# A change to a kernel

A Trainium2 kernel in raw Bass. Each change is traced through the code before it is run; then its result is given, and at the end why.

## The inputs

From the reference program:

~~~python
D_MODEL = 1024
BATCH = 1
SEQ = 256
DEPTH = 2
N_BRANCH = 4
MIX_W = D_MODEL // N_BRANCH
HEAD_DIM = 64
CONV_A_K = 31
NA_HEADS = MIX_W // HEAD_DIM
NA_ROWS = 8
NA_COLS = 16
GRID_W = 64
DIL_HEADS = MIX_W // HEAD_DIM
DIL_PAIRS = ((128, 1), (512, 4), (2048, 16))
SWA_Q_HEADS = MIX_W // HEAD_DIM
SWA_KV_HEADS = SWA_Q_HEADS // 2
SWA_WINDOW = 128
Q_BLOCK = 128
ROPE_THETA = 500000.0
ROPE_DIMS = HEAD_DIM // 4
D_FF = 2816
FFN_CONV_K = 3
EPS = 1e-6
NEG_INF = -1e30
IN_SIZES = (
    N_BRANCH * D_MODEL,
    2 * MIX_W,
    3 * NA_HEADS * HEAD_DIM,
    3 * DIL_HEADS * HEAD_DIM,
    SWA_Q_HEADS * HEAD_DIM,
    2 * SWA_KV_HEADS * HEAD_DIM,
)
N_IN = sum(IN_SIZES)
IN_SPLITS = [int(s) for s in np.cumsum(IN_SIZES)[:-1]]
CTX_LEN = 256
N_MOD = 9
D_MIX = 1024
F_GROUPS = 4
F_GROUP_DIM = 64
F_W = F_GROUPS * F_GROUP_DIM
CONV_HEADS = 4
CONV_HEAD_DIM = 64
CONV_W = CONV_HEADS * CONV_HEAD_DIM
CONV_K = 3
MLA_HEADS = 8
QK_NOPE = 64
QK_ROPE = 32
V_DIM = 64
OFF_F = 0
def setup_inputs(seed=0):
    out = dict(first_inputs(seed))
    for name, value in second_inputs(seed + 1).items():
        if name != "x":
            out[name + "_2"] = value
    return out
def setup_inputs(seed=0):
    import zlib
    import numpy as np
    out = dict(_drawn_inputs(seed))
    spreads = {}
    factors = {'g_mix': 3.826,
     'gate_b': 8.0,
     'a_conv_b': 5.487,
     'a_ln_g': 4.441,
     'a_ln_b': 8.0,
     'na_qn': 8.0,
     'na_kn': 8.0,
     'na_rpb': 3.624,
     'dil_qn': 8.0,
     'dil_kn': 8.0,
     'swa_qn': 8.0,
     'swa_kn': 8.0,
     'swa_sink': 8.0,
     'g_ffn': 2.687,
     'ffn_conv_b': 5.36,
     'ctx_2': 5.291,
     'ffn1_norm_2': 8.0,
     'mix_norm_2': 7.998,
     'q_norm_2': 64.0,
     'w_uq_2': 2.941,
     'kv_norm_2': 64.0,
     'ffn2_norm_2': 64.0,
     'final_norm_2': 8.162}
    for name, (base, spread) in spreads.items():
        noise = np.random.default_rng([zlib.crc32(name.encode()), seed]).standard_normal(out[name].shape)
        drawn = base * np.exp(spread * noise) if base else spread * noise
        out[name] = __import__('jax').numpy.asarray(drawn.astype(out[name].dtype))
    for name, factor in factors.items():
        out[name] = (out[name] * factor).astype(out[name].dtype)
    return out
~~~

## The kernel

This version passes the check below. Parts that the changes do not touch are left out, as marked.

~~~python
from contextlib import ExitStack
import numpy as np
import concourse.bass as bass
from concourse import mybir
ALU = mybir.AluOpType
ACT = mybir.ActivationFunctionType
F32 = mybir.dt.float32
F32R = mybir.dt.float32r
AX_X = mybir.AxisListType.X
P = 128
DEPTH = 2
D = 1024
DC = D // P
# ... lines 14 to 27 left out
N_MOD = 9
# ... lines 29 to 31 left out
MOD_UNITS = N_MOD * D // 256
MOD_HALF = MOD_UNITS // 2
MOD_AHEAD = 24
MOD_GROUP = MOD_UNITS // 3
MOD_TWICE = (2, 4, 6, 8)
UNIT = 2048
RAW = 4
# ... lines 39 to 41 left out
def table_arrays():
    t = {}
# ... lines 44 to 50 stand in the diff
    cos, sin, rot = np.ones((DH, SEQ)), np.zeros((DH, SEQ)), np.zeros((DH, DH))
    for i in range(8):
        cos[i] = cos[i + 8] = np.cos(ang[:, i])
        sin[i] = sin[i + 8] = np.sin(ang[:, i])
        rot[i + 8, i] = -1.0
        rot[i, i + 8] = 1.0
    t["cos1"], t["sin1"], t["rot1"] = np.tile(cos, (2, 1)), np.tile(sin, (2, 1)), np.kron(np.eye(2), rot)
    q = (np.arange(2)[None, :, None] * P + np.arange(P)[:, None, None])
    k = np.arange(SEQ)[None, None, :]
# ... lines 60 to 62 left out
    t["dil_bias"] = np.where(count > 0, 0.0, NEG).reshape(P, -1)
    t["swa_bias"] = np.where(abs(d) <= 128, 0.0, NEG).reshape(P, -1)
    w = np.arange(P)[:, None] % GRID_W
# ... lines 66 to 71 left out
    for axis, at in enumerate((pos // GRID_W, pos % GRID_W)):
        ang = (at.astype(np.float32)[None, :] * inv[:, None]).astype(np.float32).astype(np.float64)
        for half in range(2):
            r = slice(axis * 16 + half * 8, axis * 16 + half * 8 + 8)
            cos[r], sin[r] = np.cos(ang), np.sin(ang)
# ... lines 77 to 79 left out
    t["cos2"], t["sin2"], t["rot2"] = np.tile(cos, (4, 1)), np.tile(sin, (4, 1)), np.kron(np.eye(4), rot)
    a = 2 * np.pi * np.outer(np.arange(64), np.arange(64)) / 64
    t["dft_d"] = np.concatenate([np.kron(np.eye(2), np.cos(a)), np.kron(np.eye(2), np.sin(a))], 1) / 8
    a = 2 * np.pi * (np.outer(np.arange(SEQ), np.arange(SEQ)) % SEQ) / SEQ
    t["dft_c"] = (np.cos(a) / 16).reshape(2, P, SEQ).transpose(1, 0, 2).reshape(P, -1)
    t["dft_s"] = (-np.sin(a) / 16).reshape(2, P, SEQ).transpose(1, 0, 2).reshape(P, -1)
    at, where = 0, {}
    for name, v in t.items():
# ... lines 88 to 94 stand in the diff
    def __init__(self, name, n, shape, tiles, parts, split=True):
        self.name, self.n, self.shape, self.tiles, self.split = name, n, shape, tiles, split
        self.parts = [(lambda d: d, parts)] if callable(parts) else parts
        self.el = int(np.prod(shape))
        assert self.el <= UNIT
        self.s0 = self.t0 = None
        self.mods = {}
        self.loads = len(self.parts)
def plan_stream(A):
# ... lines 104 to 107 left out
    mod = [Phase(f"2.{l}.mod", MOD_UNITS, (DC, 256), 0, mod_cols(A["w_mod_2"][l]), split=False) for l in range(DEPTH)]
# ... lines 109 to 116 left out
        for name, first in (("naq", OFF_NA), ("nak", OFF_NA + 256), ("nav", OFF_NA + 512),
                            ("dilq", OFF_DIL), ("dilk", OFF_DIL + 256), ("dilv", OFF_DIL + 512)):
# ... lines 119 to 139 left out
        for name, first, width, tiles in (("q01", 1024, 256, 2), ("q2", 1280, 128, 1), ("kv", 1408, 256, 2)):
# ... lines 141 to 156 left out
    given = mod_order()
# ... lines 158 to 172 left out
        p.after = q
    ph[-1].after = None
    return ph, mod, order
def mod_order():
    given, u = {}, 0
    for l in range(DEPTH):
        for kind, k, gate in slots_block1():
# ... lines 180 to 188 left out
def mods_block2(l):
    if l == 0:
        return [[2 * k, 2 * k + 1] for k in range(MOD_AHEAD // 2)]
    return [[MOD_AHEAD + 2 * k, MOD_AHEAD + 2 * k + 1] for k in range(4)] + [[MOD_AHEAD + 8 + k] for k in range(4)]
def mods_block1(l, k):
    first = l * MOD_HALF + k + sum(1 for e in MOD_TWICE if e < k)
    return list(range(first, first + (2 if k in MOD_TWICE else 1)))
# ... lines 196 to 199 left out
def steps(eng, n, head=0):
# ... lines 201 to 214 left out
def build(nc, A, out, tables, where):
# ... lines 216 to 245 left out
    for r in rows:
        done, n = 0, r.shape[0]
# ... lines 248 to 256 left out
    with ExitStack() as ctx:
        def sem(name):
            return ctx.enter_context(nc.semaphore(name))
        def psum(name, shape):
            return ctx.enter_context(nc.psum_tensor(name, shape, F32))
        def sb_in(scope):
            return lambda name, shape, dt=F32: scope.enter_context(nc.sbuf_tensor(name, shape, dt))
        sb = sb_in(ctx)
        raw = sb("raw", [P, RAW, UNIT])
        whi = sb("whi", [P, 2, UNIT], F32R)
        wlo = sb("wlo", [P, 2, UNIT], F32R)
        x = sb("x", [P, DC, SEQ])
        sq = sb("sq", [P, 2, 512])
        root = sb("root", [P, 512])
        rstd = sb("rstd", [P, 512])
        few = sb("few", [P, 16])
# ... lines 273 to 283 stand in the diff
        peak = sb("peak", [P, 2, 2])
        npeak = sb("npeak", [P, 2, 2])
        psm = sb("psm", [P, 2, 2])
        esink = sb("esink", [P, 2, 2])
        rsum = sb("rsum", [P, 2, 2])
        sink = sb("sink", [P, DEPTH, 4])
        peak2 = sb("peak2", [P, 2, 4])
        npeak2 = sb("npeak2", [P, 2, 4])
        psm2 = sb("psm2", [P, 2, 4])
        rsum2 = sb("rsum2", [P, 2, 4])
        def tab(tile, names, name):
            first = where[names[0]][0]
            a, n = where[name]
            return tile[:, a - first:a - first + n]
# ... lines 298 to 362 left out
        stat = psum("stat", [P, 512])
        op_ = psum("op", [P, 512])
        acc, sp_, (ptp, rotp) = ([b[:, i * 512:(i + 1) * 512] for i in range(2)] for b in (acc2, sp2, turns))
# ... lines 366 to 372 stand in the diff
        def pcol_at(key, off, j, i):
            if i is None:
                return pcol(key, off + j)
            return par[:, bass.ds(i * 4 + (column[key] + off + j), 1)]
        s_raw = [sem(f"s_raw{r}") for r in range(RAW)]
# ... lines 378 to 382 left out
        s_shared = sem("s_shared")
# ... lines 384 to 432 left out
        s_cx = sem("s_cx")
        s_pad2 = sem("s_pad2")
# ... lines 435 to 442 stand in the diff
        s_f1e = sem("s_f1e")
        s_f2 = sem("s_f2")
# ... lines 445 to 507 left out
        def pairs_block2(last):
            out_ = []
            def score(h, q0, k0, n):
                r, rr = slice(DH * (h % 2), DH * (h % 2) + DH), slice(ROPE * (h % 4), ROPE * (h % 4) + ROPE)
                return [(qn[r, h // 2, q0:q0 + P], kn[r, h // 2, k0:k0 + n]),
                        (qrope[rr, h // 4, q0:q0 + P], krope[rr, k0:k0 + n])]
            for seg in range(1 if last else 2):
                for i in range(MLA_H // 2):
                    for tiles in (((0,), (1,)) if seg == 0 else ((0, 1),)):
                        q0 = seg * SEQ + P * tiles[0]
                        w = P * len(tiles)
                        out_.append(dict(
                            tiles=len(tiles),
                            scores=[[score(2 * i + e, seg * SEQ + P * t, seg * SEQ, 512 // len(tiles)) for t in tiles]
                                    for e in range(2)],
                            v=[[v2[:, 2 * seg + kt, VD * (2 * i + e):VD * (2 * i + e) + VD] for kt in range(512 // w)]
                               for e in range(2)],
                            w=w, hi=h2_hi[:, 4 + i, q0:q0 + w], lo=h2_lo[:, 4 + i, q0:q0 + w]))
            return out_
        def score_banks(b):
            return (sp2, acc2)[b % 2]
        slots1 = slots_block1()
# ... lines 530 to 535 left out
        def c2_done(l):
            return sum(2 * (1 if m == DEPTH - 1 else 2) for m in range(l + 1))
        plain_total = 8 * DEPTH + DC
        def norm_mod(l, i, nseg):
            return norm_x(nseg, None, h2_hi, h2_lo,
                          bias=lambda c, s: mods[:, l, 3 * i * DC + c, s:s + 1],
                          gain_of=lambda c, s: mod_gs[:, l, i, c, s:s + 1], split=l == DEPTH - 1 and i == 1)
# ... lines 543 to 548 left out
            return (sp_ if ring == 4 and j % 2 else acc)[(ph.t0 + ph.tiles * j + m) % 2]
        def down_bank(ph, j):
            pairs = (acc, sp_) if ph.name[0] == "1" else (sp_, acc)
# ... lines 552 to 559 stand in the diff
        @block.sync
        def _(sp):
            def load(ph, j, g, unit):
                dst = raw[:, g % RAW, 0:ph.el]
                dst = dst.rearrange("p (c n) -> p c n", c=ph.shape[0])
                for where_to, src in ph.parts:
                    sp.dma_start(where_to(dst), src(unit)).then_inc(s_raw[g % RAW], 16)
            def slot_free(g):
                if g < RAW:
                    return
                p, j = order[g - RAW]
                if p.split:
                    sp.wait_ge(s_lo, p.s0 + j + 1)
                else:
                    sp.wait_ge(s_modmm, mod_at(p, j) + 1)
            for ph in phases:
                head = ph.n if any(ph.mods.values()) else 0
                if head == 0 and ph.n > 2 * RAW:
                    for p, j in (order[g - RAW] for g in ph.g[0:RAW]):
                        if not p.split:
                            sp.wait_ge(s_modmm, mod_at(p, j) + 1)
                for j, i in steps(sp, ph.n, head):
                    if i is None:
                        slot_free(ph.g[j])
                        load(ph, j, ph.g[j], j)
                        for l, u in ph.mods[j]:
                            mod = mod_phases[l]
                            slot_free(mod.g[u])
                            load(mod, u, mod.g[u], u)
                    else:
                        sp.wait_ge(s_lo, sp.snap(i * 4 + (ph.s0 + j - RAW + 1)))
# ... lines 591 to 595 left out
        def _(pool):
            pool.memset(eps[:], EPS).then_inc(s_eps, 1)
            pool.memset(cond[:, :, :], 0.0).then_inc(s_condzero, 1)
            for b, p0, take, c0, c1, src in pieces[1::2]:
                pool.dma_start(prow[p0:p0 + take, b, c0:c1], src).then_inc(s_prow_odd, 16)
            for l in range(DEPTH):
                pool.dma_start(sink[:, l, :], A["swa_sink"][l:l + 1, :].broadcast_to([P, 4])).then_inc(s_sink, 16)
            pool.wait_ge(s_turned, 4 + row_turns)
            a, n = where[BLOCK1[0]][0], t1.shape[1]
            pool.dma_start(t1[:, :], tables[:, a:a + n]).then_inc(s_tab1, 16)
            for l in range(DEPTH):
                if l:
                    pool.wait_ge(s_accfree, by_name[f"1.{l}.glu"].t0)
                    a, n = where[BLOCK1[0]][0], t1.shape[1]
                    pool.dma_start(t1[:, :], tables[:, a:a + n]).then_inc(s_tab1, 16)
# ... lines 611 to 622 left out
                for j in range(1, BRANCHES):
                    for m in range(0, DC, 4):
# ... lines 625 to 627 left out
                        pool.tensor_tensor(gates[:, m:m + 4, :], gates[:, m:m + 4, :], gates[:, DC * j + m:DC * j + m + 4, :],
                                           ALU.add).then_inc(s_mix, 1)
            pool.wait_ge(s_accfree, by_name[f"1.{DEPTH - 1}.up"].t0)
            pool.dma_start(cstage[:, :, :], A["ctx_2"][0].rearrange("(t p) d -> p t d", p=P)).then_inc(s_cx, 16)
            for l in range(DEPTH):
                pool.wait_ge(s_accfree, by_name[f"2.{l}.in"].t0)
                a, n = where[BLOCK2[0]][0], t2.shape[1]
                pool.dma_start(t2[:, :], tables[:, a:a + n]).then_inc(s_tab2, 16)
# ... lines 636 to 638 left out
        def _(pe):
# ... lines 640 to 648 left out
            def norm(spec):
                if len(spec["chunks"]) == DC:
                    w_ = spec["width"]
                    pe.wait_ge(s_sum, n("sum", DC - 1))
                    if n("norm"):
                        pe.wait_ge(s_flat, n("norm"))
                    if n("mod"):
                        pe.wait_ge(s_modout, n("mod"))
                    pe.matmul(stat[:, 0:w_], spec["mat"], rstd[:, 0:w_], start=True, stop=False)
                    pe.wait_ge(s_sq, n("sq", sum(len(parts) for parts in spec["chunks"])))
# ... lines 659 to 672 left out
            def unit(name, j, i, hi, lo, width, weights, c0=0, ring=2):
# ... lines 674 to 676 left out
                for m in range(ph.tiles):
# ... lines 678 to 688 left out
                    bank = bank_of(ph, j, m, ring)[:, 0:width]
# ... lines 690 to 695 left out
            def first_units(name, hi, lo, width, fresh):
                ph = by_name[name]
                pe.wait_ge(s_accfree, ph.t0)
                for step in range(DC + LAG):
                    if step < DC:
                        pe.wait_ge(s_hl, n("hl", fresh))
                    for e, k in ((0, step), (1, step - LAG)):
# ... lines 703 to 706 left out
                        for m in range(2):
                            bank = bank_of(ph, e, m, 4)[:, 0:width]
# ... lines 709 to 715 left out
            def down(name, hi, lo, width, c0, alo0):
                ph = by_name[name]
                for j in range(DC):
# ... lines 719 to 721 left out
                    bank = down_bank(ph, j)[:, 0:width]
# ... lines 723 to 730 left out
            def values(t, hi, lo, c0, nk, tok, wcols, slot, width):
                if t >= 2:
                    pe.wait_ge(s_accfree, t - 1)
                bank = acc[t % 2][:, 0:width]
# ... lines 735 to 742 left out
            def scores(a, job):
# ... lines 744 to 746 left out
                bank = sp_[b % 2]
# ... lines 748 to 788 left out
            def pair_turn(a, job):
# ... lines 790 to 792 left out
                for e in range(2):
                    for c in range(4):
                        dst = e * 512 + ((c % 2) * 2 + c // 2 if job["tiles"] == 2 else c) * P
                        ins = pe.transpose(turns[:, dst:dst + P], pr2[:, b % 2, e, c * P:(c + 1) * P], ident)
# ... lines 797 to 806 left out
                ins.then_inc(s_o, 1)
            def mod_unit(l, u):
# ... lines 809 to 828 stand in the diff
                turn([stage[:, t, (c + e) * P:(c + e + 1) * P] for e in range(2) for t in range(2)])
            norm(norm_x(1, ("g_mix", 0), h1_hi, h1_lo))
# ... lines 831 to 834 left out
            for l in range(DEPTH):
# ... lines 836 to 851 left out
                for k in range(DC):
                    bank, cols = acc[ph.t0 % 2][:, 0:SEQ], slice(k * 256, k * 256 + P)
# ... lines 854 to 866 left out
                for kind, k, gate in slots1:
                    if kind == "prep":
                        norm(norm_heads(l, k))
                    if kind == "mean":
                        pe.wait_ge(s_conv, 2 * l + 1)
                        pe.wait_ge(s_flat, n("norm"))
                        for c in range(2):
                            ins = pe.matmul(stat[:, 0:SEQ], ones, y1[:, c, :], start=(c == 0), stop=(c == 1))
                        ins.then_inc(s_mean, 1)
                    if kind == "var":
                        norm(norm_conv(l))
                    if kind == "head" and k < 12:
# ... lines 879 to 885 left out
                    if kind == "head":
                        mine = mods_block1(l, k)
# ... lines 888 to 901 stand in the diff
                        if n("rot"):
                            pe.wait_ge(s_roped, rope_done(l, k) - 1)
                        w = 512 if k < 5 else 256
                        pe.matmul(rotp[:, 0:w], tab(t1, BLOCK1, "rot1"), head_tiles(k), start=True, stop=True).then_inc(s_rot, 1)
# ... lines 906 to 912 stand in the diff
                for j in range(BRANCHES):
                    if j == 0:
# ... lines 915 to 933 left out
            for l in range(DEPTH):
                nm = f"2.{l}."
                last = l == DEPTH - 1
# ... lines 937 to 947 left out
                T = SEQ if last else 512
# ... lines 949 to 987 left out
                pe.matmul(rotp[:, 0:SEQ], tab(t2, BLOCK2, "rot2"), krope[:, 0:SEQ], start=True, stop=True).then_inc(s_rot, 1)
# ... lines 989 to 1010 left out
                for m in range(2):
                    ins = pe.matmul(rotp[:, m * SEQ:(m + 1) * SEQ], tab(t2, BLOCK2, "rot2"), qrope[:, m, 0:SEQ],
# ... lines 1013 to 1015 left out
                pairs, mine = pairs_block2(last), mods_block2(l)
                pe.wait_ge(s_roped, rope2_done(l, 1))
                pe.wait_ge(s_f1e, 2 * n("four"))
                pe.wait_ge(s_f2lo, n("four"))
# ... lines 1020 to 1043 stand in the diff
                for j, i in steps(pe, 4):
                    unit(nm + "out", j, i, h2_hi, h2_lo, T, plain(256))
                ffn(nm + "ffn2", 1 if last else 2, norm_mod(l, 2, 1 if last else 2))
# ... lines 1047 to 1051 left out
                for c in range(0, DC, 4):
                    turn([fin[:, c + e, t * P:(t + 1) * P] for e in range(4)])
        @block.scalar
# ... lines 1055 to 1061 stand in the diff
                return act.activation(out_, in_, ACT.Copy, **kw)
            def round_next(name, j, i):
                ph = by_name[name]
                to, e = next_unit(ph, j)
                if to is None:
                    return
                s, el, slot = ph.s0 + j + 1, to.el, to.g[e] % RAW
                act.wait_ge(s_raw[slot], at(to.landed[e], 0, i, 4 * ph.loads))
# ... lines 1070 to 1081 stand in the diff
                src = (ptp, op_)[k % 2]
                w = int(np.prod(dst.shape[1:]))
# ... lines 1084 to 1086 left out
                copy(dst, src).then_inc(s_turned, 1)
# ... lines 1088 to 1092 left out
            def round_second(ph, part):
                s, slot, half = ph.s0 + 1, ph.g[1] % RAW, ph.el // 2
                cols = slice(part * half, part * half + half)
# ... lines 1096 to 1099 left out
                copy(whi[:, s % 2, cols], raw[:, slot, cols]).then_inc((s_half, s_hi)[part], 1)
# ... lines 1101 to 1148 left out
            def round_norm(spec):
                for src, lo_, w, g_, b_, hi, lo in spec["jobs"]:
# ... lines 1151 to 1155 left out
                    if b_ is None:
                        copy(hi, v).then_inc(s_hh, 1)
# ... lines 1158 to 1194 left out
            def pair_turned(a, job):
# ... lines 1196 to 1199 left out
                copy(prt2[:, b % 2, :, :], turns[:, :].rearrange("p (e k) -> p e k", e=2)).then_inc(s_pts, 1)
            def pair_hi(a, job):
                b = n("job") + a
                act.wait_ge(s_o, b + 1)
                copy(job["hi"], op_[:, 0:job["w"]]).then_inc(s_ohi, 1)
            def attend(jobs, k):
                if 0 <= k - 1 < len(jobs):
# ... lines 1207 to 1210 left out
                    copy(jobs[k - 1]["prt"][:, b % 2, :], ptp[:, :]).then_inc(s_pts, 1)
                if 0 <= k - 2 < len(jobs):
# ... lines 1213 to 1216 left out
                    copy(job["hi"], op_[job["rows"], 0:w]).then_inc(s_ohi, 1)
# ... lines 1218 to 1220 left out
            copy(whi[:, 0, 0:phases[0].el], raw[:, 0, 0:phases[0].el]).then_inc(s_hi, 1)
# ... lines 1222 to 1228 left out
            for l in range(DEPTH):
# ... lines 1230 to 1239 left out
                for q_, name in enumerate(("naq", "nak", "nav", "dilq", "dilk", "dilv", "swq", "swkv")):
                    round_next(nm + name, 0, None)
                    ph = by_name[nm + name]
                    for m in range(ph.tiles):
# ... lines 1244 to 1247 left out
                        else:
                            first = {"naq": 0, "nak": 2, "dilq": 4, "dilk": 6, "swq": 8, "swkv": 10}[name]
                            dst = qk[:, first + m, :]
                        tile_out(ph.t0 + m, dst, P if name == "swkv" and m >= 1 else SEQ).then_inc(s_accfree, 1)
                if l == 0:
                    act.wait_ge(s_condzero, 1)
                    act.wait_ge(s_turned, 4 + row_turns)
                    for s, key in enumerate(("c", "c_ctx")):
                        a = column[key]
                        act.activation(cond[:, :, s:s + 1], par[:, a:a + DC].rearrange("p (c a) -> p c a", a=1),
                                       ACT.Silu).then_inc(s_cond, 1)
                jobs = jobs_block1(l)
                for kind, k, gate in slots1:
                    if kind == "prep":
# ... lines 1262 to 1264 left out
                    if kind == "var":
                        squares(norm_conv(l), [(s_conv, 2 * l + 2)])
                        take_root(norm_conv(l))
                    if kind == "head" and k == 0:
                        act.wait_ge(s_zb, l + 1)
                        act.activation(sg_conv, y1[:, :, :], ACT.Tanh, scale=0.5).then_inc(s_zt, 1)
                    if gate is not None:
# ... lines 1272 to 1279 stand in the diff
                            t = ph.t0 + 2 * gate + m
                            act.wait_ge(s_acc, t + 1)
                            act.activation(gates[:, 2 * gate + m, :], acc[t % 2][:, 0:SEQ], ACT.Tanh, scale=0.5,
                                           bias=pcol(("gate_b", l), 2 * gate + m)).then_inc(s_accfree, 1)
                    if kind == "head" and k == 1:
                        act.wait_ge(s_ya, l + 1)
# ... lines 1286 to 1293 stand in the diff
                for c in range(2):
                    act.wait_ge(s_mix, 6 * l + 5 + c)
                    copy(h1_hi[:, 4 * c:4 * c + 4, :], gates[:, 4 * c:4 * c + 4, :], scale=0.5).then_inc(s_mixhi, 1)
# ... lines 1297 to 1302 left out
                for j, i in steps(act, FC, 2):
# ... lines 1304 to 1307 left out
                    if j >= 2:
                        act.wait_ge(s_af, at(FC * l - 1, j, i))
                        dst = a1_hi[:, j - 2, :] if i is None else a1_hi[:, bass.ds(i * 4 + (j - 2), 1), :].rearrange("p a t -> p (a t)")
                        copy(dst, af1[:, j % 2, :]).then_inc(s_ahi, 1)
# ... lines 1312 to 1318 left out
                for j in (FC, FC + 1):
                    act.wait_ge(s_af, FC * l + j - 1)
                    copy(a1_hi[:, j - 2, :], af1[:, j % 2, :]).then_inc(s_ahi, 1)
# ... lines 1322 to 1336 left out
            for l in range(DEPTH):
                nm = f"2.{l}."
                last = l == DEPTH - 1
                def ffn(name, nseg, spec, mods_ready, after, after_ph):
                    act.wait_ge(s_mod, mods_ready)
                    round_norm(spec)
                    T = nseg * SEQ
# ... lines 1344 to 1364 left out
                T = SEQ if last else 512
# ... lines 1366 to 1368 left out
                for j in range(4):
# ... lines 1370 to 1372 left out
                    for m in range(2):
                        act.wait_ge(s_acc, ph.t0 + 2 * j + m + 1)
                        bank = bank_of(ph, j, m, 4)[:, 0:T]
                        if j == 2:
                            copy(u2[:, m, 0:nseg, 1:1 + SEQ], bank.rearrange("p (s t) -> p s t", s=nseg)).then_inc(s_accfree, 1)
                        else:
                            copy((fr, cb)[j][:, m, 0:T], bank).then_inc(s_accfree, 1)
# ... lines 1380 to 1395 left out
                for seg in range(nseg):
                    f = n("four", 1)
                    for ch in range(2):
# ... lines 1399 to 1401 left out
                        copy(fab[:, ch, :, :], sp_[ch][:, :].rearrange("p (a b) -> p a b", a=2)).then_inc(s_f1e, 1)
# ... lines 1403 to 1405 left out
                    copy(h2_hi[:, 0:2, seg * SEQ:(seg + 1) * SEQ], ptp[:, :].rearrange("p (a b) -> p a b", a=2))\
# ... lines 1407 to 1413 left out
                round_next(nm + "ukv", 0, None)
                ph = by_name[nm + "ukv"]
# ... lines 1416 to 1434 stand in the diff
                        act.wait_ge(s_c2, j)
                        copy(h2_hi[:, 2 + ch, seg * SEQ:(seg + 1) * SEQ], conv_out(j)).then_inc(s_c2hi, 1)
                n("job", len(pairs))
                ns = 1 if last else 2
# ... lines 1439 to 1441 left out
                if last:
# ... lines 1443 to 1453 left out
        def _(dve):
            n = Count()
            def settle():
                dve.drain()
            def rest_next(name, j, i):
                ph = by_name[name]
                to, e = next_unit(ph, j)
# ... lines 1461 to 1481 left out
            def add_square(spec, c):
                w_ = spec["width"]
                squared = n("sq", len(spec["chunks"][c]))
                if c < DC - 1:
# ... lines 1486 to 1490 left out
                    else:
                        dve.tensor_tensor(rstd[:, 0:w_], rstd[:, 0:w_], v, ALU.add).then_inc(s_sum, 1)
                n("chunk", 1)
            def flatten(spec):
# ... lines 1495 to 1499 left out
                dve.transpose(root[:, 0:w_], stat[:, 0:w_]).then_inc(s_flat, 1)
            def scale_norm(spec, flat=False):
# ... lines 1502 to 1508 left out
                dve.transpose(rstd[:, 0:w_], inv[:, 0:w_ // 32].rearrange("p (b r) -> p b r", r=1)
                              .broadcast_to([P, w_ // 32, 32])).then_inc(s_rstd, 1)
                settle()
                late = None
                def rest(job, k):
# ... lines 1514 to 1518 left out
                    else:
                        dve.scalar_tensor_tensor(lo, v, b_, f32(hi), ALU.add, ALU.subtract).then_inc(s_hl, 1)
                for job in spec["jobs"]:
# ... lines 1522 to 1532 left out
                    late = (job, k)
# ... lines 1534 to 1587 left out
            def pair_peaks(a, job):
# ... lines 1589 to 1592 left out
                settle()
                dve.tensor_scalar(npeak2[:, b % 2, 0:seg], peak2[:, b % 2, 0:seg], -MLA_SCALE, None, ALU.mult)\
                   .then_inc(s_peak, 1)
            def pair_normalise(a, job):
# ... lines 1597 to 1600 left out
                settle()
                for i in range(seg):
                    e, t = divmod(i, job["tiles"])
                    pr = pr2[:, b % 2, e, t * w:(t + 1) * w]
                    ins = dve.tensor_scalar(pr, pr, rsum2[:, b % 2, i:i + 1], None, ALU.mult)
                ins.then_inc(s_prob, 1)
            def pair_lo(a, job):
# ... lines 1608 to 1622 stand in the diff
                for s_i in groups:
                    a = column[(("ffn1_norm_2", "mix_norm_2", "ffn2_norm_2")[s_i], l)]
                    g_ = par[:, a:a + DC].rearrange("p (c a) -> p c a", a=1).broadcast_to([P, DC, 2])
                    dve.scalar_tensor_tensor(mod_gs[:, l, s_i, :, :], v[:, (3 * s_i + 1) * DC:(3 * s_i + 2) * DC, :], 1.0, g_,
                                             ALU.add, ALU.mult)
# ... lines 1628 to 1630 left out
                settle()
            dve.wait_ge(s_hi, 1)
            dve.tensor_tensor(wlo[:, 0, 0:phases[0].el], raw[:, 0, 0:phases[0].el], f32(whi[:, 0, 0:phases[0].el]),
# ... lines 1634 to 1642 left out
            for l in range(DEPTH):
# ... lines 1644 to 1670 left out
                for h in range(4):
                    dve.wait_ge(s_flip, 4 * l + h + 1)
                    dve.tensor_tensor(rpb[:, h, :].rearrange("p (b c) -> p b c", c=GRID_W),
                                      (sp_[0], sp_[1], ptp, op_)[h][:, :].rearrange("p (b c) -> p b c", c=GRID_W),
                                      mask, ALU.add).then_inc(s_rpbm, 1)
                jobs = jobs_block1(l)
                for kind, k, gate in slots1:
                    if kind == "prep":
                        scale_norm(norm_heads(l, k))
                    if kind == "mean":
                        dve.wait_ge(s_mean, l + 1)
                        for m in range(2):
                            ins = dve.scalar_tensor_tensor(y1[:, m, :], stat[:, 0:SEQ], -1.0 / 256, y1[:, m, :],
                                                           ALU.mult, ALU.add)
                        ins.then_inc(s_conv, 1)
                    if kind == "var":
                        scale_norm(norm_conv(l))
                        settle()
                        for m in range(2):
                            ins = dve.tensor_scalar(y1[:, m, :], y1[:, m, :], pcol(("a_ln_b", l), m), None, ALU.add)
                        ins.then_inc(s_zb, 1)
                    if kind == "head" and k == 0:
                        dve.wait_ge(s_zt, l + 1)
                        dve.scalar_tensor_tensor(y1[:, :, :], sg_conv, 1.0, y1[:, :, :], ALU.add, ALU.mult).then_inc(s_ya, 1)
                    if kind == "head" and k < 12:
                        peaks(k, jobs[k], True)
                    if kind == "head":
                        attend(jobs, k)
# ... lines 1699 to 1713 stand in the diff
                        if k >= 2:
                            c_, s_ = (tab(t1, BLOCK1, w).rearrange("p (a t) -> p a t", a=1).broadcast_to([P, tiles, SEQ])
                                      for w in ("cos1", "sin1"))
                            dve.wait_ge(s_rot, n("rot", 1))
                            rt = hf[:, 0, 0:tiles * SEQ].rearrange("p (a t) -> p a t", a=tiles)
                            dve.tensor_tensor(rt, rotp[:, 0:tiles * SEQ].rearrange("p (a t) -> p a t", a=tiles), s_, ALU.mult)
# ... lines 1720 to 1726 stand in the diff
                ph = by_name[nm + "branch"]
                for j in range(BRANCHES):
                    rest_next(nm + "branch", j, None)
                    for m in range(DC):
# ... lines 1731 to 1733 left out
                        dve.scalar_tensor_tensor(gate, gate, 1.0, bank_of(ph, j, m, 4)[:, 0:SEQ], ALU.add, ALU.mult).then_inc(s_accfree, 1)
                for c in range(2):
                    dve.wait_ge(s_mixhi, 2 * l + c + 1)
                    s = slice(4 * c, 4 * c + 4)
# ... lines 1738 to 1741 left out
                for j in range(4):
# ... lines 1743 to 1746 left out
                    for m in range(2):
                        t = ph.t0 + 2 * j + m
                        dve.wait_ge(s_acc, t + 1)
                        dve.tensor_tensor(x[:, 2 * j + m, :], acc[t % 2][:, 0:SEQ], x[:, 2 * j + m, :], ALU.add).then_inc(s_accfree, 1)
# ... lines 1751 to 1762 left out
                for j, i in steps(dve, FC, 2):
# ... lines 1764 to 1776 left out
                    for half, dst in enumerate((cg, cu)):
                        dve.scalar_tensor_tensor(dst[:, b, 0:SEQ - 1], bank_of(ph, j, half, 4)[:, 1:SEQ], wcol(2, half, j, i),
                                                 dst[:, b, 0:SEQ - 1], ALU.mult, ALU.add).then_inc(s_accfree, 1)
# ... lines 1780 to 1785 left out
                for h in range(2):
                    ph = by_name[nm + f"down{h}"]
                    spec = norm_mod(0, 0, 2) if l == DEPTH - 1 else norm_x(1, ("g_mix", l + 1), h1_hi, h1_lo)
                    for j, i in steps(dve, DC):
# ... lines 1790 to 1793 left out
                        dve.tensor_tensor(x[:, j, :], down_bank(ph, j)[:, 0:SEQ], x[:, j, :], ALU.add).then_inc(s_accfree, 1)
# ... lines 1795 to 1797 left out
            for l in range(DEPTH):
                nm = f"2.{l}."
                last = l == DEPTH - 1
# ... lines 1801 to 1807 left out
                def ffn(name, nseg, spec, s_i, after, after_ph):
                    scale_norm(spec)
                    T = nseg * SEQ
# ... lines 1811 to 1840 left out
                T = SEQ if last else 512
# ... lines 1842 to 1873 left out
                dve.tensor_tensor(kx, kx, hf[:, 0, 0:SEQ], ALU.add).then_inc(s_roped, 1)
# ... lines 1875 to 1885 left out
                dve.tensor_tensor(qx, qx, rt, ALU.add).then_inc(s_roped, 1)
# ... lines 1887 to 1889 left out
                def conv(seg, ch):
                    k = n("c2", 1)
                    y = conv_out(k)
                    settle()
                    for tap in range(3):
# ... lines 1895 to 1898 left out
                        else:
                            dve.scalar_tensor_tensor(y, u, w, y, ALU.mult, ALU.add)
                        settle()
                    dve.tensor_tensor(y, y, cb[:, ch, seg * SEQ:(seg + 1) * SEQ], ALU.mult).then_inc(s_c2, 1)
                def conv_lo(seg, ch):
                    k = n("c2lo", 1)
                    dve.wait_ge(s_c2hi, k)
# ... lines 1906 to 1929 stand in the diff
                ns = 1 if last else 2
                spec = norm_mod(l, 2, ns)
# ... lines 1932 to 1941 left out
                if last:
# ... lines 1943 to 1951 left out
def kernel(**inputs):
# ... lines 1953 to 1960 left out
    tables, where = table_arrays()
# ... lines 1962 to 1967 left out
~~~

## The check

Each version is built for the chip and then run in the instruction-level simulator with its race detector on. The run must end, and the outputs must be finite and agree with the reference within bounds. A version can fail by a data race, a semaphore race, a deadlock, NaN or inf, wrong values, a read of memory that it has not written, or a refusal by the build. The simulator fills memory that was never written with NaN and refuses most reads of bytes that still belong to an earlier tile. The race detector takes semaphore waits and drains, with what follows from them, as order. Queue order serves between TensorE's matmuls and transposes, except in the row-tile case below; on another engine it does not order a compute instruction's write after an earlier compute instruction's read, whatever the distance. It also counts as data races, when nothing orders them, two engines on one PSUM bank and 32-partition quadrant, reads included; two matmuls from different row tiles of one tiling mode into one bank and quadrant; and two Pool instructions in which different Q7 cores both read or both write the same 16 partitions, the cores being counted from each operand's start partition. A wait on an engine's compute instruction covers its earlier compute instructions. Most reads of SBUF or PSUM bytes last written under another tensor's name are refused, padding included.

## Change 1, to the kernel above

~~~diff
--- before.py
+++ after.py
@@ -44,7 +44,6 @@
     t["ident"] = np.eye(P)
     t["ones"] = np.ones((P, P))
     t["heads"] = np.kron(np.eye(2), np.ones((DH, DH)))
-    t["cond_row"] = np.tile(np.eye(32)[:, 0:2], (4, 1))
     pos = np.arange(SEQ)
     inv = np.float32(500000.0) ** (-np.arange(0, 16, 2, dtype=np.float32) / np.float32(16))
     ang = (pos.astype(np.float32)[:, None] * inv[None, :].astype(np.float32)).astype(np.float32).astype(np.float64)
@@ -88,7 +87,7 @@
         where[name] = (at, v.shape[1])
         at += v.shape[1]
     return np.concatenate([v.astype(np.float32) for v in t.values()], 1), where
-SHARED = ("ident", "ones", "heads", "cond_row")
+SHARED = ("ident", "ones", "heads")
 BLOCK1 = ("cos1", "sin1", "rot1", "dil_count", "dil_bias", "swa_bias", "na_bias", "flip")
 BLOCK2 = ("cos2", "sin2", "rot2", "dft_d", "dft_c", "dft_s")
 class Phase:
@@ -273,11 +272,11 @@
         inv = sb("inv", [P, 16])
         hf = sb("hf", [P, 2, 512])
         par = sb("par", [P, row_blocks * P])
-        shared = sb("shared", [P, 3 * P + 2])
+        shared = sb("shared", [P, 3 * P])
         eps = sb("eps", [P, 1])
         warm = sb("warm", [P, 1])
         cond = sb("cond", [P, DC, 32])
-        mod_row = sb("mod_row", [P, 2, 256])
+        mod_t = sb("mod_t", [P, 2, 128])
         mods = sb("mods", [P, DEPTH, N_MOD * DC, 2])
         mod_gs = sb("mod_gs", [P, DEPTH, 3, DC, 2])
         mod_gates = sb("mod_gates", [P, DEPTH, 3, DC, 2])
@@ -366,7 +365,6 @@
         ident = tab(shared, SHARED, "ident")
         ones = tab(shared, SHARED, "ones")
         heads = tab(shared, SHARED, "heads")
-        cond_row = tab(shared, SHARED, "cond_row")
         def pcol(key, c=0):
             a = column[key]
             return par[:, a + c:a + c + 1]
@@ -435,8 +433,6 @@
         s_condzero = sem("s_condzero")
         s_cond = sem("s_cond")
         s_modmm = sem("s_modmm")
-        s_modrow = sem("s_modrow")
-        s_modt = sem("s_modt")
         s_modout = sem("s_modout")
         s_mod = sem("s_mod")
         s_f1 = sem("s_f1")
@@ -552,8 +548,16 @@
             return pairs[j // 2 % 2][(ph.t0 + j) % 2]
         def next_unit(ph, j):
             return (ph, j + 1) if j + 1 < ph.n else (ph.after, 0)
-        def mod_bank(u):
-            return (stat, rotp)[u % 2] if u < MOD_UNITS else stat
+        def mod_batches():
+            given, done = {}, []
+            for l, us, alternate in ([(0, mods_block1(l, k), True) for l in range(DEPTH) for kind, k, _ in slots1 if kind == "head"]
+                                     + [(1, us, False) for l in range(DEPTH) for us in mods_block2(l)]):
+                bank = (stat, rotp)[len(done) % 2] if alternate else stat
+                free = sum(done[:-1] if alternate else done)
+                given.update({(l, u): (bank, e, free) for e, u in enumerate(us)})
+                done.append(len(us))
+            return given
+        mod_place = mod_batches()
         def mod_at(p, u):
             return mod_phases.index(p) * MOD_UNITS + u
         block = ctx.enter_context(nc.Block())
@@ -809,20 +813,16 @@
                 k = n("mod", 1) - 1
                 g = mod_phases[l].g[u]
                 pe.wait_ge(s_raw[g % RAW], mod_phases[l].landed[u])
-                if k >= 2:
-                    pe.wait_ge(s_modout, k - 1 if k < MOD_UNITS else k)
+                bank, e, free = mod_place[l, u]
+                if e == 0 and free:
+                    pe.wait_ge(s_modout, free)
+                to = bank[:, 64 * e:64 * e + 64].rearrange("p (m i) -> p m i", m=2)
                 for c in range(DC):
-                    r = slice(32 * (c % 4), 32 * (c % 4) + 32)
-                    ins = pe.matmul(mod_bank(k)[r, 0:256], cond[:, c, :], raw[:, g % RAW, c * 256:(c + 1) * 256],
-                                    start=(c < 4), stop=(c >= 4))
+                    w = raw[:, g % RAW, c * 256:(c + 1) * 256].rearrange("p (m q i) -> p m q i", m=2, q=4)
+                    for q in range(4):
+                        ins = pe.matmul(to[32 * q:32 * q + 32, :, :], cond[:, c, :], w[:, :, q, :],
+                                        start=(c == 0), stop=(c == DC - 1))
                 ins.then_inc(s_modmm, 1)
-            def mod_turn():
-                k = n("modt", 1) - 1
-                pe.wait_ge(s_modrow, k + 1)
-                for m in range(2):
-                    ins = pe.matmul(mod_bank(k)[:, 256 + 2 * m:258 + 2 * m], mod_row[:, k % 2, m * P:(m + 1) * P],
-                                    cond_row, start=True, stop=True)
-                ins.then_inc(s_modt, 1)
             pe.wait_ge(s_shared, 16)
             pe.wait_ge(s_x, 16)
             for c in range(0, DC, 2):
@@ -888,14 +888,11 @@
                         if k == 0:
                             pe.wait_ge(s_cond, 2)
                             pe.wait_ge(s_flat, n("norm"))
-                        else:
-                            mod_turn()
                         mod_unit(0, mine[0])
                     if gate is not None:
                         unit(nm + "gates", gate, None, h1_hi, h1_lo, SEQ, plain(256))
                     if kind == "head":
                         for u in mine[1:]:
-                            mod_turn()
                             mod_unit(0, u)
                     if kind == "prep" and k >= 2:
                         pe.wait_ge(s_plain, n("plain", 1) + 2)
@@ -906,7 +903,6 @@
                         n("rot", 1)
                     if kind == "head":
                         attend(jobs, k)
-                mod_turn()
                 n("job", 12)
                 n("plain", 4)
                 ph = by_name[nm + "branch"]
@@ -1020,24 +1016,16 @@
                 pe.wait_ge(s_flat, n("norm"))
                 pe.wait_ge(s_accfree, by_name[nm + "ukv"].t0 + 8)
                 pair_scores(0, pairs[0])
-                late = False
                 for k in range(len(pairs) + 2):
                     here = mine[k] if k < len(pairs) else []
-                    if late:
-                        mod_turn()
                     if k + 1 < len(pairs):
                         pair_scores(k + 1, pairs[k + 1])
-                    if here:
-                        mod_unit(1, here[0])
                     if 0 <= k - 2 < len(pairs):
                         pair_weigh(k - 2, pairs[k - 2])
-                    if len(here) == 2:
-                        mod_turn()
                     if 0 <= k - 1 < len(pairs):
                         pair_turn(k - 1, pairs[k - 1])
-                    if len(here) == 2:
-                        mod_unit(1, here[1])
-                    late = bool(here)
+                    for u in here:
+                        mod_unit(1, u)
                 n("job", len(pairs))
                 pe.wait_ge(s_olo, n("job"))
                 pe.wait_ge(s_c2lo, c2_done(l))
@@ -1055,7 +1043,7 @@
         def _(act):
             n = Count()
             act.dma_start(stage[:, :, :], A["x"][0].rearrange("(t p) d -> p t d", p=P)).then_inc(s_x, 16)
-            act.dma_start(shared[:, :], tables[:, 0:3 * P + 2]).then_inc(s_shared, 16)
+            act.dma_start(shared[:, :], tables[:, 0:3 * P]).then_inc(s_shared, 16)
             for b, p0, take, c0, c1, src in pieces[0::2]:
                 act.dma_start(prow[p0:p0 + take, b, c0:c1], src).then_inc(s_prow, 16)
             def copy(out_, in_, **kw):
@@ -1070,12 +1058,6 @@
                 if s >= 2:
                     act.wait_ge(s_acc, at(ph.t0, j, i, ph.tiles))
                 copy(whi[:, s % 2, 0:el], raw[:, slot, 0:el]).then_inc(s_hi, 1)
-            def mod_rows():
-                k = n("mod", 1) - 1
-                act.wait_ge(s_modmm, k + 1)
-                if k >= 2:
-                    act.wait_ge(s_modt, k - 1)
-                copy(mod_row[:, k % 2, :], mod_bank(k)[:, 0:256]).then_inc(s_modrow, 1)
             def turned(dst):
                 k = n("turn", 1)
                 act.wait_ge(s_turn, k)
@@ -1272,8 +1254,6 @@
                         round_next(nm + "gates", gate, None)
                     if kind == "head" and k < 12:
                         exps(k, jobs[k], True)
-                    if kind == "head":
-                        mod_rows()
                     if gate is not None:
                         ph = by_name[nm + "gates"]
                         for m in range(2):
@@ -1286,8 +1266,6 @@
                         copy(br_hi[:, 0:2, :], y1[:, :, :], scale=0.5).then_inc(s_yhi, 1)
                     if kind == "head":
                         attend(jobs, k)
-                        for u in mods_block1(l, k)[1:]:
-                            mod_rows()
                 n("job", 12)
                 for j in range(BRANCHES):
                     round_next(nm + "branch", j, None)
@@ -1416,19 +1394,14 @@
                 for m in range(8):
                     tile_out(ph.t0 + m, kn[:, m, :] if m < 4 else v2[:, m - 4, :], 512).then_inc(s_accfree, 1)
                 convs = [(seg, ch) for seg in range(nseg) for ch in range(2)]
-                pairs, mine = pairs_block2(last), mods_block2(l)
+                pairs = pairs_block2(last)
                 for k in range(len(pairs) + 2):
-                    here = mine[k] if k < len(pairs) else []
                     if k < len(pairs):
                         pair_exps(k, pairs[k])
-                    if here:
-                        mod_rows()
                     if 0 <= k - 2 < len(pairs):
                         pair_hi(k - 2, pairs[k - 2])
                     if 0 <= k - 1 < len(pairs):
                         pair_turned(k - 1, pairs[k - 1])
-                    if len(here) == 2:
-                        mod_rows()
                     if 0 <= k - 1 < len(convs):
                         seg, ch = convs[k - 1]
                         j = n("c2", 1)
@@ -1608,15 +1581,17 @@
                 b = n("job") + a
                 dve.wait_ge(s_ohi, b + 1)
                 dve.tensor_tensor(job["lo"], op_[:, 0:job["w"]], f32(job["hi"]), ALU.subtract).then_inc(s_olo, 1)
-            def mod_out():
-                k = n("mod", 1) - 1
-                l, u = divmod(k, MOD_UNITS)
-                dve.wait_ge(s_modt, k + 1)
+            def mod_out(l, us):
+                k, u = len(us), us[0]
+                dve.wait_ge(s_modmm, n("mod", k))
                 first = column[("b_mod_2", l)] + 2 * u
-                dve.tensor_tensor(mods[:, l, 2 * u:2 * u + 2, :],
-                                  mod_bank(k)[:, 256:260].rearrange("p (m s) -> p m s", m=2),
-                                  par[:, first:first + 2].rearrange("p (m a) -> p m a", a=1).broadcast_to([P, 2, 2]),
-                                  ALU.add).then_inc(s_modout, 1)
+                b = n("modt", 1) % 2
+                dve.transpose(mod_t[:, b, 0:64 * k], mod_place[l, u][0][:, 0:64 * k])
+                settle()
+                dve.tensor_tensor(mods[:, l, 2 * u:2 * u + 2 * k, :],
+                                  mod_t[:, b, 0:64 * k].rearrange("p (m s) -> p m s", m=2 * k)[:, :, 0:2],
+                                  par[:, first:first + 2 * k].rearrange("p (m a) -> p m a", a=1).broadcast_to([P, 2 * k, 2]),
+                                  ALU.add).then_inc(s_modout, k)
             def mod_finish(l, groups):
                 settle()
                 v = mods[:, l, :, :]
@@ -1699,15 +1674,13 @@
                     if gate is not None:
                         rest_next(nm + "gates", gate, None)
                     if kind == "head" and k >= 1:
-                        mod_out()
+                        mod_out(0, mods_block1(l, k - 1))
                     if kind == "head" and k == 1:
                         dve.wait_ge(s_yhi, l + 1)
                         dve.scalar_tensor_tensor(br_lo[:, 0:2, :], y1[:, :, :], 0.5, f32(br_hi[:, 0:2, :]),
                                                  ALU.mult, ALU.subtract).then_inc(s_ylo, 1)
                     if kind == "head":
                         attend_rest(jobs, k)
-                        for u in mods_block1(l, k)[1:]:
-                            mod_out()
                     if kind == "prep":
                         tiles = 2 if k < 5 else 1
                         pair = qk[:, 2 * k:2 * k + tiles, :]
@@ -1720,7 +1693,7 @@
                             dve.tensor_tensor(pair, pair, c_, ALU.mult)
                             settle()
                             dve.tensor_tensor(pair, pair, rt, ALU.add).then_inc(s_roped, 1)
-                mod_out()
+                mod_out(0, mods_block1(l, 13))
                 if l == DEPTH - 1:
                     mod_finish(0, range(3))
                 n("job", 12)
@@ -1906,24 +1879,19 @@
                     c = slice(seg * SEQ, (seg + 1) * SEQ)
                     dve.tensor_tensor(h2_lo[:, 2 + ch, c], conv_out(k), f32(h2_hi[:, 2 + ch, c]), ALU.subtract).then_inc(s_c2lo, 1)
                 pairs, mine = pairs_block2(last), mods_block2(l)
-                late = False
                 for k in range(len(pairs) + 2):
-                    here = mine[k] if k < len(pairs) else []
                     if k < len(pairs):
                         pair_peaks(k, pairs[k])
-                    if late:
-                        mod_out()
                     if 0 <= k - 1 < len(pairs):
                         pair_normalise(k - 1, pairs[k - 1])
                     if 0 <= k - 2 < len(pairs):
                         pair_lo(k - 2, pairs[k - 2])
-                    if len(here) == 2:
-                        mod_out()
+                    if 0 <= k - 1 < len(mine):
+                        mod_out(1, mine[k - 1])
                     if 0 <= k - 2 < len(convs):
                         conv_lo(*convs[k - 2])
                     if 0 <= k - 1 < len(convs):
                         conv(*convs[k - 1])
-                    late = bool(here)
                 mod_finish(1, range(2) if l == 0 else (2,))
                 n("job", len(pairs))
                 ph = by_name[nm + "out"]
~~~

### Trace

1. Inventory of hunks, in order.
- Tables: `cond_row` leaves `t` and `SHARED`; `shared` shrinks to `3 * P`, as does its DMA.
- SBUF: `mod_row` [P,2,256] becomes `mod_t` [P,2,128].
- Semaphores `s_modrow` and `s_modt` go.
- `mod_bank` becomes `mod_batches`/`mod_place`: bank (`stat` or `rotp`), index e, `free` count.
- PE `mod_unit`: 32 matmuls of N=64 into four quadrants; `mod_turn` and its calls go; block 2 mods move to the end of each trip.
- ACT: `mod_rows` and its calls go.
- DVE: `mod_out(l, us)` transposes 64k columns, drains, adds bias, and increments `s_modout` by k; its calls move.

2. Table and space. `tab` slices relative to `where[names[0]][0]`, and `where` is rebuilt from `t`. `shared` covers columns 0 to 383, exactly ident, ones and heads. All printed uses of `cond_row` are removed. SBUF shrinks.

3. Does the arithmetic still come out? `w` is `(m q i)` with m=2, q=4 and 32 elements of i, so quadrant q receives out[32q+s, m, i] = sum over D of cond[., s] times weight column 128m+32q+i. DVE transposes 32x32 blocks, which the Trainium skill's Vector page states, giving mod_t[32q+i, 32m+s]. The view `(m s)` with m=2k has s=32, and `[:, :, 0:2]` keeps the two conditions. This gives column 128m+p at partition p, the layout that `mods[:, l, 2u+m, s]` needs. For a pair, e=1 sits at columns 64 to 127 and becomes m=2,3, while `us` is consecutive, so `2 * u:2 * u + 4` and `first:first + 4` match.

4. Accumulation flags. c=0 has start in each quadrant, c=7 stop. The four q groups are in different quadrants, so no start clears another's bits. The start of e=1 clears bits across the bank for the quadrant, including e=0's columns; e=0 has finished all eight c, and the Trainium skill's PSUM page says only bits are cleared, not data. All use K=128, hence one row tile. Every byte that the transpose reads is written: 128 partitions by 64k columns. Cond columns 2 to 31 come from the zeroing memset, waited through `s_condzero`, then `s_cond`.

5. Batch counts. Block 1 has 14 heads per layer, with singles except at k=2,4,6,8, so 18 units. Layer 0 ends at unit 17; layer 1 k=13 gives 18+13+4=35. Batch 0: stat, free 0. Batch 1: rotp, free sum([])=0. Batch 2 (k=2, two units): stat, free 1. Batch 3: rotp, free 2. Batch 4: free 4, covering batches 0 to 2. Each waits for the batch two back, on its own bank. Batch 27 waits for batches 0 to 25. Block 2 starts with free=36, then 38, always stat with everything before it drained. l=0 has 12 pairs with 24 units; the last has 8 pairs with 8+4 units, ending at 35. `mod_place` keys (0,u) and (1,u) are complete.

6. Semaphores. `n("mod", k)` returns the value after the addition, as `dve.wait_ge(s_rot, n("rot", 1))` requires. DVE waits 1, 2, 4, 5, ... on `s_modmm`, and PE increments once per unit. `s_modout` rises by len(us), so `free` and the norm's `s_modout >= n("mod")` agree in units. Only DVE increments it. An increment of 2 on a vector instruction is new in the printed lines; the skill's overview says compute semaphores go by 1, while the language form takes a count. No printed rule makes the build refuse it; a small risk stays.

7. Same-engine order on DVE. The transpose writes `mod_t`, `settle()` drains, then the add reads. Buffer b returns two batches later, and the batch between has a drain after the earlier read. `mod_finish` drains before reading `mods`.

8. Does the first write of a bank race older readers? Head 0 writes stat after `s_flat >= n("norm")`. Batch 1 writes `rotp` at head 1 with no free wait, and the removed `mod_turn` used to wait on ACT there. DVE's rope reads of `rotp` must be ordered. The slot list is left out. With `s_flat` awaited only at k==0, and `mean` waiting for `s_flat` after the preceding norms, the printed code fits preps, then mean, var, heads. Then the var norm's `s_flat` comes from DVE after the ropes, and a wait covers earlier instructions. The same holds for layer 1's batch 15, whose free of 18 covers the older modulation reads. The unseen order leaves residual doubt, but no printed line breaks it.

9. Later users of the banks. The DC-wide norm waits `s_modout, n("mod")` before writing stat, thus covering batches 12 and 13 left in both banks. In block 2, `turns` overlaps rotp, but all new batches there are on stat. The DVE transpose of stat meets no PE write on that bank, since the next unit e=0 waits for modout; a pair's e=1 precedes the `s_modmm` value that DVE awaits.

10. Deadlock in block 1. PE at head k waits for batch k-2, emitted by DVE at head k-1 after `peaks(k-1)`, whose scores PE issued at head k-2. DVE at head k awaits both units of head k-1, which PE issues before its attend there. Weight rings: the unit order and `s_modmm` release values are unchanged. No cycle appears.

11. Deadlock in block 2. PE trip k: scores(k+1), weigh(k-2), turn(k-1), mods(k). Mods(k) wait for DVE `mod_out(1, mine[k-1])`, which follows peaks(k), normalise(k-1) and pair_lo(k-2). These need scores(k), exps(k-1), weigh(k-2), all issued before PE's mods(k). First trip: mods(0) need 36, already given. Last: `mine[11]` is taken at k=12, inside `range(14)`; for the last layer `mine[7]` at k=8. `mod_finish` comes after.

12. Removed waits. ACT loses `s_modmm` and PE loses `s_modrow`. The printed attention lines keep their own waits (`s_o`, `s_ohi`, `s_prob`, `s_acc`), and the dropped buffers have no other user. Operands are legal: the transpose reads PSUM and writes SBUF as `flatten` does, the add has both inputs in SBUF from partition 0.

13. Weighing. Layout, counts, flags, buffers and progress close. The riskiest new access is batch 1's write to `rotp` at head 1 without a wait; the `s_flat` wait at head 0, covering earlier DVE rope reads, closes it under the slot order that the printed code fits. The increment of k is a lesser doubt. The forecast is a pass.

Verdict before the run: it passes the check (chance of passing: 81 in 100).

### Result

The version passed the check.

## Why change 1 passed

A near version failed with a data race:

~~~text
PsumBankConflict: PSUM bank conflict (core 0): DVE READ(stat) and the earlier PE WRITE(stat) both use PSUM bank 6, partitions 0-31, and nothing orders them: the earlier instruction is PE instruction #854 and engine DVE is only synchronized with PE instructions through #823.
Prior Instruction I-2503 :  PE Matmult out=[dt.float32@stat_set+64:[[512, 32], [1, 64]]] in=[dt.float32@raw_set+5888:[[8192, 128], [128, 2], [1, 32]], dt.float32@cond_set+224:[[256, 128], [1, 32]]] start_tensor_calc=False stop_tensor_calc=True tile_size=(128, 32) tile_position=(0, 0) 
[cut]
~~~

From that version to this one (the hunks that bear on the fault; 4 others are left out):

~~~diff
--- before.py
+++ after.py
@@ -549,6 +549,14 @@
         def next_unit(ph, j):
             return (ph, j + 1) if j + 1 < ph.n else (ph.after, 0)
-        def mod_bank(u):
-            return stat[:, u % 8 * 64:u % 8 * 64 + 64]
+        def mod_batches():
+            given, done = {}, []
+            for l, us, alternate in ([(0, mods_block1(l, k), True) for l in range(DEPTH) for kind, k, _ in slots1 if kind == "head"]
+                                     + [(1, us, False) for l in range(DEPTH) for us in mods_block2(l)]):
+                bank = (stat, rotp)[len(done) % 2] if alternate else stat
+                free = sum(done[:-1] if alternate else done)
+                given.update({(l, u): (bank, e, free) for e, u in enumerate(us)})
+                done.append(len(us))
+            return given
+        mod_place = mod_batches()
         def mod_at(p, u):
             return mod_phases.index(p) * MOD_UNITS + u
@@ -806,11 +814,13 @@
                 g = mod_phases[l].g[u]
                 pe.wait_ge(s_raw[g % RAW], mod_phases[l].landed[u])
-                if k >= 8:
-                    pe.wait_ge(s_modout, k - 7)
+                bank, e, free = mod_place[l, u]
+                if e == 0 and free:
+                    pe.wait_ge(s_modout, free)
+                to = bank[:, 64 * e:64 * e + 64].rearrange("p (m i) -> p m i", m=2)
                 for c in range(DC):
                     w = raw[:, g % RAW, c * 256:(c + 1) * 256].rearrange("p (m q i) -> p m q i", m=2, q=4)
                     for q in range(4):
-                        ins = pe.matmul(mod_bank(k)[32 * q:32 * q + 32, :].rearrange("p (m i) -> p m i", m=2),
-                                        cond[:, c, :], w[:, :, q, :], start=(c == 0), stop=(c == DC - 1))
+                        ins = pe.matmul(to[32 * q:32 * q + 32, :, :], cond[:, c, :], w[:, :, q, :],
+                                        start=(c == 0), stop=(c == DC - 1))
                 ins.then_inc(s_modmm, 1)
             pe.wait_ge(s_shared, 16)
@@ -1574,16 +1582,15 @@
                 dve.wait_ge(s_ohi, b + 1)
                 dve.tensor_tensor(job["lo"], op_[:, 0:job["w"]], f32(job["hi"]), ALU.subtract).then_inc(s_olo, 1)
-            def mod_out():
-                k = n("mod", 1) - 1
-                l, u = divmod(k, MOD_UNITS)
-                dve.wait_ge(s_modmm, k + 1)
+            def mod_out(l, us):
+                k, u = len(us), us[0]
+                dve.wait_ge(s_modmm, n("mod", k))
                 first = column[("b_mod_2", l)] + 2 * u
+                b = n("modt", 1) % 2
+                dve.transpose(mod_t[:, b, 0:64 * k], mod_place[l, u][0][:, 0:64 * k])
                 settle()
-                dve.transpose(mod_t[:, :], mod_bank(k))
-                settle()
-                dve.tensor_tensor(mods[:, l, 2 * u:2 * u + 2, :],
-                                  mod_t[:, :].rearrange("p (m s) -> p m s", m=2)[:, :, 0:2],
-                                  par[:, first:first + 2].rearrange("p (m a) -> p m a", a=1).broadcast_to([P, 2, 2]),
-                                  ALU.add).then_inc(s_modout, 1)
+                dve.tensor_tensor(mods[:, l, 2 * u:2 * u + 2 * k, :],
+                                  mod_t[:, b, 0:64 * k].rearrange("p (m s) -> p m s", m=2 * k)[:, :, 0:2],
+                                  par[:, first:first + 2 * k].rearrange("p (m a) -> p m a", a=1).broadcast_to([P, 2 * k, 2]),
+                                  ALU.add).then_inc(s_modout, k)
             def mod_finish(l, groups):
                 settle()
@@ -1668,6 +1675,5 @@
                         rest_next(nm + "gates", gate, None)
                     if kind == "head" and k >= 1:
-                        for u in mods_block1(l, k - 1):
-                            mod_out()
+                        mod_out(0, mods_block1(l, k - 1))
                     if kind == "head" and k == 1:
                         dve.wait_ge(s_yhi, l + 1)
~~~

The place most likely to break is DVE reading a modulation product while PE writes the next one. The checker counts two engines on one PSUM bank and quadrant as a race even at disjoint columns. The Trainium skill's PSUM page gives the same bank × quadrant rule for the chip.

The near version put every unit in `stat`, at `u % 8 * 64`, and waited on `s_modout` only `if k >= 8`. Its message names a PE write at `stat_set+64` with the `cond_set+224` operand. That is slot 1, chunk 7, likely unit 1. The DVE access is a read of `stat` with no id, likely unit 0's transpose at head 1.

Here `(stat, rotp)[len(done) % 2]` puts unit 0 in `stat` and unit 1 in `rotp`. A later block 1 batch returns to a bank only after `pe.wait_ge(s_modout, free)`, with `free = sum(done[:-1])`, so the batch two back has been read. Block 2 stays on `stat`, but there `free` is the sum of all earlier batches.

Two units of one batch share a bank. They are safe because `dve.wait_ge(s_modmm, n("mod", k))` waits for both before the single transpose. The kernel before the change also alternated banks in block 1, through `mod_bank`, with waits on `s_modout`.

The trace in hindsight. The forecast was right. Steps 5 and 9 decided it: the free counts 1, 2, 4, then 36 and 38, recount correctly, and the DVE wait covers a whole batch.



Step 8 rests on left-out lines: the slot order "preps, then mean, var, heads" is inferred from the printed branches. Step 10's order of scores also leans on lines not printed. The pass shows that no race or deadlock arises in the simulator; it does not show that either inferred order is the real one.

It also settles step 6's doubt about `.then_inc(s_modout, k)` with k = 2 for the build and the simulator. What the chip does with that increment is not run.

To carry over. When matmul results are packed as column slices of one PSUM bank and another engine reads them, check that every read waits for all writes issued so far to that bank and quadrant, and that the next write waits for the read. Disjoint columns do not separate two engines.
